# A change to a kernel

A Trainium2 kernel in raw Bass for eight cores. Each change is traced through the code before it is run; then its result is given, and at the end why.

## The inputs

From the reference program:

~~~python
D_MODEL = 1024
BATCH = 8
SEQ = 8192
DEPTH = 2
DEC_BATCH = 8
DEC_SEQ = 4096
PAST_LEN = 128
ATT_GROUPS = ((128, 1), (512, 4), (2048, 16))
ATT_HEADS = 8
ATT_HEAD_DIM = 64
ATT_GROUP_WIDTH = ATT_HEADS * ATT_HEAD_DIM
ATT_QKV_WIDTH = len(ATT_GROUPS) * 3 * ATT_GROUP_WIDTH
ROPE_DIM = ATT_HEAD_DIM // 4
ROPE_THETA = 500000.0
MLSTM_HEADS = 4
MLSTM_QK_DIM = D_MODEL // (2 * MLSTM_HEADS)
MLSTM_V_DIM = D_MODEL // MLSTM_HEADS
MLSTM_CHUNK = 128
MLSTM_IN_WIDTH = 2 * MLSTM_HEADS * MLSTM_QK_DIM + 2 * MLSTM_HEADS * MLSTM_V_DIM + 4 * MLSTM_HEADS
FFN_HIDDEN = int(math.ceil(8 * D_MODEL / 3 / 256)) * 256
N_MIXERS = 2
RMS_EPS = 1e-6
kernel_name = "hybrid_dilated_attn_mlstm_encoder"
def setup_inputs(seed: int = 0) -> dict:
    key = jax.random.key(seed)
    ks = iter(jax.random.split(key, 40))
    nrm = lambda shape, s=1.0: s * jax.random.normal(next(ks), shape, jnp.float32)
    dense = lambda fi, fo, s=1.0: nrm((fi, fo), s * fi ** -0.5)
    gain = lambda n: 1.0 + nrm((n,), 0.02)
    H = MLSTM_HEADS
    b_gates = jnp.concatenate([nrm((H,), 0.1), 3.0 + nrm((H,), 0.5), nrm((H,), 0.1), 3.0 + nrm((H,), 0.5)])
    return {
        "x_prompt": nrm((BATCH, SEQ, D_MODEL)),
        "x_sample": nrm((DEC_BATCH, DEC_SEQ, D_MODEL)),
        "c_prompt": nrm((BATCH, D_MODEL)),
        "c_sample": nrm((DEC_BATCH, D_MODEL)),
        "l0_ada_w": dense(D_MODEL, 6 * D_MODEL, 0.5),
        "l0_ada_b": nrm((6 * D_MODEL,), 0.02),
        "l0_norm1": gain(D_MODEL),
        "l0_attn_w_qkv": dense(D_MODEL, ATT_QKV_WIDTH),
        "l0_attn_w_o": dense(ATT_GROUP_WIDTH, D_MODEL),
        "l0_norm2": gain(D_MODEL),
        "l0_ffn_w_gu": dense(D_MODEL, 2 * FFN_HIDDEN),
        "l0_ffn_w_down": dense(FFN_HIDDEN, D_MODEL),
        "l1_ada_w": dense(D_MODEL, 6 * D_MODEL, 0.5),
        "l1_ada_b": nrm((6 * D_MODEL,), 0.02),
        "l1_norm1": gain(D_MODEL),
        "l1_mlstm_w_in": dense(D_MODEL, MLSTM_IN_WIDTH),
        "l1_mlstm_b_gates": b_gates,
        "l1_mlstm_head_norm": gain(MLSTM_HEADS * MLSTM_V_DIM),
        "l1_mlstm_w_out": dense(MLSTM_HEADS * MLSTM_V_DIM, D_MODEL),
        "l1_norm2": gain(D_MODEL),
        "l1_ffn_w_gu": dense(D_MODEL, 2 * FFN_HIDDEN),
        "l1_ffn_w_down": dense(FFN_HIDDEN, D_MODEL),
        "final_norm": gain(D_MODEL),
    }
~~~

## The kernel

This version passes the check below. Parts that the changes do not touch are left out, as marked.

~~~python
import numpy as np
from contextlib import ExitStack
import concourse.bass as bass
import concourse.mybir as mybir
from concourse.bass_utils import run_bass_kernel_spmd
F32 = mybir.dt.float32
BF16 = mybir.dt.bfloat16
AF = mybir.ActivationFunctionType
ALU = mybir.AluOpType
D = 1024
NK = 8
TT = 512
# ... lines 13 to 17 left out
class Dep:
    __slots__ = ("w", "r", "tw", "we", "tr", "pend", "const")
    def __init__(self):
        self.const = False
        self.w = None
        self.r = {}
        self.tw = 0.0
        self.we = None
        self.tr = {}
        self.pend = []
class V:
    __slots__ = ("ap", "dep")
    def __init__(self, ap, dep):
        self.ap = ap
        self.dep = dep
class Tile(Dep):
    __slots__ = ("h",)
    def __init__(self, h):
        super().__init__()
        self.h = h
# ... lines 38 to 57 left out
class Rec:
    __slots__ = ("eng", "go", "reads", "writes", "dur", "done", "deps")
    def __init__(self, eng, go, reads, writes, dur):
        self.eng = eng
        self.go = go
        self.reads = reads
        self.writes = writes
        self.dur = dur
        self.done = False
        self.deps = list(dict.fromkeys(reads + writes))
LAT = 0.15
class Prog:
    CE = ("pe", "act", "dve", "pool")
    ALLE = ("pe", "act", "dve", "pool", "sp")
    def __init__(self, nc):
        self.nc = nc
        self.es = ExitStack()
        self.esem = {e: self.es.enter_context(nc.semaphore("c_" + e)) for e in self.CE}
        self.cnt = {e: 0 for e in self.CE}
        self.ring = {}
        self.rpos = {}
        self.ruse = {}
        for q, n in (("sp", 28), ("pool", 20), ("act", 2)):
            self.ring[q] = [self.es.enter_context(nc.semaphore(f"d_{q}{i}")) for i in range(n)]
            self.rpos[q] = 0
            for s_ in self.ring[q]:
                self.ruse[s_] = 0
        self.seen = {e: {} for e in self.ALLE}
        self.stream = {e: [] for e in self.ALLE}
        self.nops = 0
        self.vt = {e: 0.0 for e in self.ALLE}
        self.vdma = 0.0
        self.lazy = []
# ... lines 91 to 153 left out
    def run(self, threads):
# ... lines 155 to 215 left out
    def _waits(self, eng, reads, writes, is_dma):
        need = {}
        def add(tok):
# ... lines 219 to 233 left out
        for k, v_ in need.items():
# ... lines 235 to 237 left out
            waits.append((k, v_))
# ... lines 239 to 254 left out
    def _op(self, eng, fn, reads, writes, dur):
# ... lines 256 to 262 left out
        self.stream[eng].append((waits, fn, self.esem[eng], 1))
        self.nops += 1
    def dma(self, q, out, in_, more=(), turn=False, after=(), gates=()):
        reads = [d for d in (in_.dep, *more) if not d.const]
        writes = [out.dep, *gates]
        dur = 0.55 if q == "pool" else 0.1
        after = list(after)
        self.later(q, lambda: self._dma(q, out, in_, reads, writes, dur, turn, after), reads, writes + after, dur)
    def _dma(self, q, out, in_, reads, writes, dur, turn, after):
        t = self._start(q, reads, writes + after) + dur
        self.vt[q] = t
        nb = _n(out) * _ap(out).shape[0] * (2 if _half(out) else 4)
# ... lines 275 to 281 left out
        if use > 0 and self.seen[q].get(sem, 0) < 16 * use:
            self.seen[q][sem] = 16 * use
            waits.append((sem, 16 * use))
# ... lines 285 to 288 left out
        if turn:
            self.stream[q].append((waits, lambda e: e.dma_start_transpose(out=oap, in_=iap), sem, 16))
        else:
            self.stream[q].append((waits, lambda e: e.dma_start(out=oap, in_=iap), sem, 16))
        self.nops += 1
    def barrier(self):
# ... lines 295 to 300 left out
        for e in self.ALLE:
            waits = []
            for k, v_ in toks:
                if self.seen[e].get(k, 0) < v_:
                    self.seen[e][k] = v_
                    waits.append((k, v_))
            if waits:
                self.stream[e].append((waits, None, None, 0))
# ... lines 309 to 337 left out
    def tt(self, eng, out, in0, in1, op, also=()):
        o, a, b = out.ap, in0.ap, in1.ap
        self.op(eng, lambda e: e.tensor_tensor(out=o, in0=a, in1=b, op=op), [in0, in1] + list(also), [out],
                self.cost(eng, out, in0, in1))
# ... lines 342 to 374 left out
        def fn(e, items=items):
# ... lines 376 to 380 left out
        for o, l, r, st, sp_ in items:
# ... lines 382 to 386 left out
        def fn(e, items=items):
# ... lines 388 to 392 left out
class Phase:
    def __init__(self, P, name):
        self.P = P
        self.nc = P.nc
        self.name = name
        self.es = ExitStack()
        self.n = 0
    def __enter__(self):
        return self
    def sb(self, shape, dt):
        self.n += 1
        h = self.es.enter_context(self.nc.sbuf_tensor(f"{self.name}_s{self.n}", list(shape), dt))
        return Tile(h)
    def ps(self, shape, dt=F32):
# ... lines 407 to 415 left out
class Parts:
    def __init__(self, h, n):
        self.h = h
        self.deps = [Dep() for _ in range(n)]
class Carve:
    def __init__(self, t, o=0):
        self.h = t.h
        self.o = o
    def sb(self, shape, dt):
        n = (2 if dt == F32 else 1)
        for k in shape[1:]:
            n *= k
        ap = self.h[0:shape[0], self.o:self.o + n]
        self.o += (n + 31) // 32 * 32
        assert self.o <= self.h.shape[1]
        if dt == F32:
            ap = ap.bitcast(F32)
        if len(shape) == 3:
            ap = ap.rearrange("p (a b) -> p a b", a=shape[1])
        return Tile(ap)
class Ring:
    def __init__(self, items):
        self.items = items
        self.i = 0
    def peek(self):
        return self.items[self.i % len(self.items)]
    def next(self):
        x = self.items[self.i % len(self.items)]
        self.i = (self.i + 1) % len(self.items)
        return x
# ... lines 446 to 472 left out
def build(S0, S1):
    nc = bass.Bass("TRN2", target_bir_lowering=False)
    T = S0 + S1
    NT = T // TT
    NJ = T // 128
    SEG = ((0, S0), (S0, S1))
    def seg_of_row(r0):
        return 0 if r0 < S0 else 1
    def din(name, shape, dt=F32):
        return nc.dram_tensor(name, list(shape), dt, kind="ExternalInput").ap()
    def dscr(name, shape, dt):
        return nc.dram_tensor(name, list(shape), dt, kind="Internal").ap()
# ... lines 485 to 500 left out
    wout_d = din("wout", [D, D])
    yp = nc.dram_tensor("yp", [S0, D], F32, kind="ExternalOutput").ap()
    ys = nc.dram_tensor("ys", [S1, D], F32, kind="ExternalOutput").ap()
    MOD = [dscr(f"MOD{l}", [2, 6 * D], F32) for l in range(2)]
    XA = dscr("XA", [T, D], F32)
    XB = dscr("XB", [T, D], F32)
    QKV = [dscr(f"QKV{g}", [T, 1544], BF16) for g in range(3)]
    OG = [dscr(f"OG{g}", [T, 520], F32) for g in range(3)]
# ... lines 509 to 514 stand in the diff
    HF = dscr("HF", [T, D], F32)
    dIN = Dep()
    dIN.const = True
    dMOD = [[Dep() for _ in range(12)] for _ in range(2)]
    dQ = [[Dep() for _ in range(NJ)] for _ in range(3)]
    P = Prog(nc)
# ... lines 521 to 529 left out
    def load_w(ph, wd, ncols, nk=NK, c0=0, k0=0):
        tiles = []
        for k in range(k0, k0 + nk):
            t = ph.sb([128, ncols], BF16)
            P.dma("pool", t[:], V(wd[k * 128:(k + 1) * 128, c0:c0 + ncols], dIN))
            tiles.append(t)
        return tiles
    def bcast(ap, n):
        return ap.unsqueeze(2).to_broadcast([128, ap.shape[1], n])
    def load_row(t, l, s, which):
        for hf in range(2):
            P.dma("sp", t[:, hf * 512:(hf + 1) * 512],
                  V(MOD[l][s:s + 1, which * D + hf * 512: which * D + (hf + 1) * 512].to_broadcast([128, 512]),
                    dMOD[l][which * 2 + hf]))
# ... lines 544 to 555 stand in the diff
            which = cb // 4
            P.dma("sp", V(aap, adep), V(adaw_d[l][:, cb * 256:(cb + 1) * 256].rearrange("(k p) f -> p k f", p=128), dIN))
            o = 5 * D + 6 * D * l + cb * 256
            P.dma("sp", br[:], V(vrow_d[:, o:o + 256], dIN))
            if which in (1, 4):
                o = (2 * l + (which == 4)) * D + (cb % 4) * 256
                P.dma("sp", gr[:], V(vrow_d[:, o:o + 256], dIN))
            return aap, adep, br, gr
        def gen(self, l, cbs):
            nxt = self.load(l, cbs[0])
            for i, cb in enumerate(cbs):
                aap, adep, br, gr = nxt
                if i + 1 < len(cbs):
# ... lines 569 to 575 stand in the diff
                P.tt("dve", mr[:], V(pap, pr), br[:], ALU.add)
                if cb // 4 in (1, 4):
                    P.stt(mr[:], mr[:], 1.0, gr[:], ALU.add, ALU.mult)
                P.dma("pool", V(MOD[l][:, cb * 256:(cb + 1) * 256], dMOD[l][cb // 2]), mr[:])
    class Norm:
        def __init__(self, ph, rstd, nx=3, nh=2, ntmp=2):
            self.x_r = Ring([ph.sb([128, D], F32) for _ in range(nx)])
            self.tmp_r = Ring([ph.sb([128, D], F32) for _ in range(ntmp)])
            self.h_r = Ring([ph.sb([128, D], BF16) for _ in range(nh)])
            self.ss_r = Ring([ph.sb([128, 2], F32) for _ in range(4)])
            self.a = ph.sb([128, D], F32)
            self.sh = ph.sb([128, D], F32)
            self.rstd = rstd
# ... lines 589 to 608 left out
    class ResAdd:
        def __init__(self, ring):
            self.t_r = ring
# ... lines 612 to 640 left out
    class A2:
        def __init__(self, ph, s_, o, pc, nb, npe=3):
            self.pc, self.nb = pc, nb
            self.v_r = Ring([Parts(ph.sb([128, pc + 1, 520], BF16).h, 3) for _ in range(nb)])
            self.qT_r = Ring([ph.sb([128, 4, pc * 128], BF16) for _ in range(nb)])
            self.kT_r = Ring([Parts(ph.sb([128, 4, (pc + 1) * 128], BF16).h, 3) for _ in range(nb)])
            self.pe_r = Ring([ph.sb([128, 4, 256], BF16) for _ in range(npe)])
            self.pt_r = Ring([ph.sb([128, 8, 256], BF16) for _ in range(4)])
            self.os_r = Ring([ph.sb([128, 2, 260], F32) for _ in range(2)])
            self.s_, self.o = Ring(s_), Ring(o)
            self.ctx = {}
# ... lines 652 to 654 left out
        def deps(self, g, r0, n, d):
            return dQ[g][r0 // 128:(r0 + d * (n - 1)) // 128 + 1]
        def issue_loads(self, pc):
# ... lines 658 to 661 left out
            NQT = L // 128
            qT, kT, v = self.qT_r.next(), self.kT_r.next(), self.v_r.next()
# ... lines 664 to 667 left out
            def kv(r, n, i, u, half):
# ... lines 669 to 690 left out
        def threads(self, pieces, made=None, more=None):
            self.nprep = self.nsc = self.npv = 0
            self.free = set()
            self.pts = {}
            self.n = len(pieces)
            return [self.pv(pieces), self.score(pieces), self.prep(pieces, made, more)]
        def prep(self, pieces, made, more):
            for i, pc in enumerate(pieces):
                yield lambda: self.npv >= i - self.nb + 1
                if made is not None:
                    s, g, p, n0, nq = pc
                    soff, S = SEG[s]
                    d = GROUPS[g][1]
                    last = soff + p + d * min(128 * (n0 + nq) + 63, S // d - 1)
                    yield lambda: made(last) or not more()
                    if not more():
                        self.n = i
                        return
                self.issue_loads(pc)
                self.nprep = i + 1
        def score(self, pieces):
            G_ = 0
            for i, pc in enumerate(pieces):
# ... lines 714 to 717 left out
                v, qT, kT, nq, NQT = self.ctx[pc]
                for u in range(nq + 1):
# ... lines 720 to 729 left out
                    for q in range(2):
                        yield kT.deps + [qT], [self.s_]
                        sx = self.s_.next()
                        items = []
                        for ci in range(2):
                            c = 2 * q + ci
                            for hh in range(2):
                                pr = slice(hh * 64, (hh + 1) * 64)
# ... lines 738 to 747 left out
        def pv(self, pieces):
            for i, pc in enumerate(pieces):
# ... lines 750 to 755 left out
                v, qT, kT, nq, NQT = self.ctx[pc]
                for n in range(nq):
                    yield lambda: (i, n + 1) in self.pts
                    osb = self.os_r.next()
                    two = [self.pts[i, n], self.pts[i, n + 1]]
                    for hv in range(2):
                        yield [two[0][0], two[1][0]] + v.deps, [self.o]
                        o = self.o.next()
                        items = []
# ... lines 765 to 785 left out
    wo_t, wout_t = [], []
    def mem_gu(l, q, mem):
        wgq[l][q] = [mem.sb([128, 2, (JQ[q + 1] - JQ[q]) * 128], BF16) for _ in range(NK)]
    def load_gu(l, q, old=()):
# ... lines 790 to 794 left out
    with Phase(P, "a") as ph:
# ... lines 796 to 800 left out
        nm = Norm(ph, "exp", nx=2, ntmp=1)
# ... lines 802 to 805 left out
        sps = ph.ps([128, 2, 512], F32)
        qk_r = Ring([[ph.ps([128, 512], F32) for _ in range(2)]])
        v_r = Ring([ph.ps([128, 512], F32)])
        ops_ = ph.ps([128, 512], F32)
        a2 = A2(ph, [sps, ph.ps([128, 2, 512], F32)], [ops_], 4, 2)
        cv = Carve(pre)
        awt = []
# ... lines 813 to 823 stand in the diff
        for st in st_r.items:
            P.memset("pool", V(st.h[:, 1024:1544].rearrange("p (h c) -> p h c", c=65)[:, :, 64:65], st.deps[2]), 1.0)
        xs = {}
        ctx = {}
        def ld(t):
            x = nm.x_r.next()
            cs = cs_r.next()
            P.dma("sp", x[:], V(xin[t * 128:(t + 1) * 128, :], dIN))
            P.dma("sp", cs[:], V(rope_d[t * 128:(t + 1) * 128, :], dIN))
            xs[t] = (x, cs)
        cnt = {"prep": 0, "main": 0, "ada": 0}
        def prep():
            for t in range(NJ):
                yield lambda: cnt["main"] >= t - 1
                if t not in xs:
                    ld(t)
                if t + 1 < NJ:
                    ld(t + 1)
                x, cs = xs.pop(t)
                if t * 128 in (0, S0):
                    nm.rows(0, 0, seg_of_row(t * 128))
                hT = hT_r.next()
                ctx[t] = (hT, cs)
                nm.go(x, hT.h[:], hT)
                cnt["prep"] = t + 1
        def main():
            for t in range(NJ):
# ... lines 851 to 854 left out
                for g in range(3):
                    qk = qk_r.next()
                    vv = v_r.next()
                    st = st_r.next()
# ... lines 859 to 873 left out
                    for c, e, op in ((0, 8, ALU.subtract), (8, 0, ALU.add)):
                        P.tt("dve", V(o4[:, :, :, c:c + 8], st.deps[0]), V(a4[:, :, :, c:c + 8], ra_),
                             V(b4[:, :, :, e:e + 8], rb_), op, also=[st.deps[1]])
# ... lines 877 to 880 left out
                    P.copy("act", V(st.h[:, 1024:1544].rearrange("p (h c) -> p h c", c=65)[:, :, 0:64], st.deps[2]),
                           V(vv.h[:].rearrange("p (h c) -> p h c", c=64), vv))
                    P.dma("pool", V(QKV[g][t * 128:(t + 1) * 128, :], dQ[g][t]), V(st.h[:], st.deps[0]), st.deps[1:])
                cnt["main"] = t + 1
# ... lines 885 to 890 stand in the diff
            yield lambda: cnt["ada"] >= 1
            yield from prep()
        pieces = all_pieces()
# ... lines 894 to 900 stand in the diff
                P.dma("pool", t[:], V(wo_d[k * 128:(k + 1) * 128, :], dIN), after=old)
                wo_t.append(t)
            mem_gu(0, 0, cv)
            load_gu(0, 0, old)
        cnt["att"] = 0
        P.run([prep_after(), ada_all(), attend(),
               *a2.threads(pieces, lambda r: cnt["att"] and cnt["main"] > r // 128, lambda: cnt["main"] < NJ), main()])
# ... lines 908 to 910 left out
    def f1_phase(l, reg):
        fa = l == 0
        nkc = 4 if fa else 8
        XI = xin if fa else XB
        wdt = None
        with Phase(P, f"f1_{l}") as ph:
            wot = wo_t if fa else wout_t
# ... lines 918 to 929 stand in the diff
                mem_gu(l, q, mems[q])
            gt1 = (ph if fa else cpre).sb([128, D], F32)
# ... lines 932 to 942 stand in the diff
                a2 = A2(Carve(reg), [ph.ps([128, 2, 512], F32)], [ph.ps([128, 512], F32)], 2, 2, 2)
                sides = a2.threads(split(pieces, 2), lambda r: cnt["h"] >= 4, lambda: True)
                tord = list(range(NT))
            else:
                hng = cpre.sb([128, D], F32)
                P.dma("sp", hng[:], V(hn_d, dIN))
                P.ts("dve", hng[:], hng[:], 0.5, ALU.mult)
                og_r = Ring([[ph.sb([128, D], F32) for _ in range(2)] for _ in range(1)])
                s4_r = Ring([ph.sb([128, 8], F32) for _ in range(2)])
                chain = Chain(ph, Ring([ph.ps([128, 4, 128], F32)]), Ring([ph.ps([128, 1, 512], F32)]),
# ... lines 953 to 971 stand in the diff
                    if b not in gate:
                        gate[b] = Dep()
                        more, gates = dOG[b], [gate[b]]
                    else:
                        more = [gate[b]]
                for t_, src in zip(og, OG if fa else (HF, SO)):
# ... lines 978 to 984 stand in the diff
                rd = rd_r.next()
                a3 = og[0].h[:].rearrange("p (h c) -> p h c", c=65)
                P.recip(V(rd.h[:].unsqueeze(2), rd), V(a3[:, :, 64:65], og[0]))
                P.tt("dve", V(ytm.h[:].rearrange("p (h c) -> p h c", c=64), ytm), V(a3[:, :, 0:64], og[0]),
# ... lines 989 to 998 stand in the diff
                P.stt(so[:], so[:], 1.0, hng[:], ALU.add, ALU.mult)
                P.ts("dve", s4[:, 0:4], s4[:, 0:4], 1.0 / 256, ALU.mult, EPS, ALU.add)
                P.tt("pool", s4[:, 4:8], s4[:, 0:4], V(nhalf.h[:].to_broadcast([128, 4]), nhalf), ALU.pow)
                for h in range(4):
                    hs_ = slice(h * 256, (h + 1) * 256)
# ... lines 1004 to 1030 stand in the diff
                        for c0 in range(0, nkc, 4):
                            if c0:
                                yield [yT] + wot, [pso]
                            P.mm([(pso.h[:], yT.h[:, c, :], wot[c].h[:, hf * 512:(hf + 1) * 512],
                                   c == 0, c == nkc - 1) for c in range(c0, c0 + 4)], [yT] + wot, [pso])
                        t = nm.tmp_r.next()
                        cols = slice(hf * 512, (hf + 1) * 512)
                        P.tt("dve", t[:, cols], pso[:], gt1[:, cols], ALU.mult)
                        P.tt("dve", x[:, cols], x[:, cols], t[:, cols], ALU.add)
                    P.dma("pool", V(XA[j * 128:(j + 1) * 128, :], Dep()), x[:])
                    hx[n] = x
                    cnt["r"] = n + 1
            def norm():
                for n in range(NJ):
                    j = jord[n]
                    tt, jj = j // 4, j % 4
                    yield lambda: cnt["r"] > n and cnt["main"] >= n // 4 - 1
                    s = seg_of_row(j * 128)
                    if n == 0 or s != seg_of_row(jord[n - 1] * 128):
                        nm.rows(l, 1, s)
                    if n % 4 == 0:
                        ctx[tt] = hT_r.next()
                    hT = ctx[tt]
                    nm.go(hx.pop(n), hT.h[:, :, jj * 128:(jj + 1) * 128], hT.deps[jj])
                    cnt["h"] = n + 1
            def unit(tt, jf):
# ... lines 1057 to 1064 left out
                for o in (0, 1):
# ... lines 1066 to 1073 left out
                    if o == 0:
                        if easy:
                            P.act(sa[:], dst[:], AF.Silu)
                        else:
                            P.act(sa[:], dst[:], AF.Tanh, scale=0.5)
                            P.stt(sa[:], sa[:], 1.0, dst[:], ALU.add, ALU.mult)
# ... lines 1080 to 1084 left out
                P.dma("pool", V(MT[jf * 128:(jf + 1) * 128, tt * TT:(tt + 1) * TT], Dep()), mt[:])
            def main():
                for i in range(0, NT):
# ... lines 1088 to 1094 stand in the diff
                                    cnt["main"] = e + 1
                    elif i > 1:
                        yield lambda: cnt["h"] >= 4 * i + 4
                        for jf in range(NJF):
                            yield from unit(tord[i], jf)
                        cnt["main"] = i + 1
            def down():
                yield lambda: a2.npv >= a2.n
                cv = Carve(reg)
                old = a2.all_deps()
                for k in range(NJF):
                    t = cv.sb([128, D], BF16)
                    P.dma("pool", t[:], V(wdn_d[l][k * 128:(k + 1) * 128, :], dIN), after=old)
                    wdt.append(t)
# ... lines 1109 to 1115 stand in the diff
            cnt["r"] = 0
            wdt = []
            if fa:
# ... lines 1119 to 1125 stand in the diff
            many = 1
            if len(wdt) < NJF:
                k0 = len(wdt)
                many = 3
                wdt = wdt + load_w(Carve(reg, k0 * D), wdn_d[l], D, nk=NJF - k0, k0=k0)
            mT_r = Ring([Parts(ph.sb([128, NJF, TT], BF16).h, 4) for _ in range(2)])
            nx = 3 if last else 4
            x_r = Ring([ph.sb([128, D], F32) for _ in range(nx)])
# ... lines 1134 to 1137 left out
            threads = [] if extra is None else [extra(ph, cnt)]
            if not last:
                nm = Norm(ph, "pow", nx=0, nh=2, ntmp=0)
# ... lines 1141 to 1157 left out
            def post(j, x):
# ... lines 1159 to 1164 left out
                r0 = j * 128
# ... lines 1166 to 1201 left out
            def main():
# ... lines 1203 to 1228 left out
    def ada1(ph, cnt):
        aw = [ph.sb([128, 8, 256], F32) for _ in range(2)]
        ada = Ada(ph, [(t.h[:], t) for t in aw], [ph.ps([128, 512], F32)])
# ... lines 1232 to 1236 left out
    class Held:
        def __init__(self, q, k, v, kT, gd, deps):
            self.q, self.k, self.v, self.kT, self.gd = q, k, v, kT, gd
            self.qd, self.kd, self.vd, self.kTd, self.gdd = deps
        def g(self, c0, c1):
            return V(self.gd[:, c0:c1], self.gdd)
    class Chain:
        def __init__(self, ph, s_, u_, c_, hp):
            self.hp = hp
            self.chat = [ph.sb([128, 257], F32) for _ in range(4)]
            self.cbf = [ph.sb([128, 257], BF16) for _ in range(4)]
            self.at_r = Ring([ph.sb([128, 4, 128], BF16) for _ in range(2)])
            self.u_r = Ring([ph.sb([128, 4, 257], F32) for _ in range(2)])
# ... lines 1250 to 1264 stand in the diff
            for dr, s in jobs:
# ... lines 1266 to 1288 stand in the diff
                yield [x.kTd, x.qd], [self.s_]
                sp_ = self.s_.next()
                P.mm([(sp_.h[:, h, :], x.kT[:, h, :], x.q[:, h, :], True, True) for h in range(4)], [x.kTd, x.qd], [sp_])
                at = self.at_r.next()
                msk = m01.h[:, c[0] * 128:(c[0] + 1) * 128].unsqueeze(1).to_broadcast([128, 4, 128])
                P.tt("dve", at[:], sp_[:], V(msk, m01), ALU.mult)
# ... lines 1295 to 1305 stand in the diff
                        P.memset("pool", self.cbf[h][:], 0.0)
                at = self.ats.pop(n)
                x = self.held.pop(n)
                us = self.u_r.next()
                rr = self.rr_r.next()
                for p_ in range(4 // hp):
                    rd = [at, x.vd, x.qd] + self.cbf[hp * p_:hp * p_ + hp]
                    yield [x.kd, x.vd], [self.c_]
                    pc = self.c_.next()
                    P.mm([(pc.h[:, b, 0:257], x.k[:, (hp * p_ + b) * 128:(hp * p_ + b + 1) * 128],
# ... lines 1316 to 1326 left out
                    items = []
                    for b in range(hp):
                        h = hp * p_ + b
                        va = x.v[:, h * 257:(h + 1) * 257]
                        items.append((pu.h[:, b, 0:257], at.h[:, h, :], va, True, False))
                        items.append((pu.h[:, b, 0:257], x.q[:, h, :], self.cbf[h].h[:], False, True))
                    P.mm(items, rd, [pu])
                    P.copy("act", us[:, hp * p_:hp * p_ + hp, :], pu[:, :, 0:257])
                    for b in range(hp):
                        h = hp * p_ + b
                        P.act(self.cbf[h][:], self.chat[h][:], AF.Copy, scale=x.g(8 + dr * 4 + h, 9 + dr * 4 + h))
                P.act(V(rr.h[:, 0:4].unsqueeze(2), rr), us[:, :, 256:257], AF.Abs)
# ... lines 1339 to 1350 stand in the diff
        cpre = Carve(pre)
        wi = [cpre.sb([128, 3088], BF16) for _ in range(5)] + [ph.sb([128, 3088], BF16) for _ in range(3)]
        def load_wi():
            for k in range(NK):
                P.dma("pool", wi[k][:], V(win_d[k * 128:(k + 1) * 128, :], dIN))
        f2_phase(0, False, ada1, wdt0, load_wi)
        uneg = ph.sb([128, 384], F32)
        P.dma("pool", uneg[:], V(uneg_d, dIN))
# ... lines 1359 to 1369 left out
        gd_r = Ring([ph.sb([128, 4, 16], F32) for _ in range(3)])
        mmr = Ring([ph.ps([128, 512], F32) for _ in range(3)])
        s_r = Ring([ph.ps([128, 4, 128], F32)])
        u_r = Ring([ph.ps([128, 2, 512], F32)])
        c_r = Ring([ph.ps([128, 2, 512], F32)])
        for kv in kv_r.items:
            P.memset("pool", V(kv.h[:, 1024:2052].rearrange("p (h c) -> p h c", c=257)[:, :, 256:257], kv.deps[2]), 1.0)
# ... lines 1377 to 1383 stand in the diff
                hT = hT_r.next()
                for jj in range(0, 4, 2):
                    P.dma("sp", hT[:, jj:jj + 2], V(HT[4 * tt + jj:4 * tt + jj + 2].rearrange("j p (k t) -> p j k t", k=NK), dIN))
                ctx[tt] = hT
        def main():
            for tt in range(NT):
                yield lambda: tt in ctx and ch.nu >= 4 * tt - 6
                hT = ctx.pop(tt)
                gt, ll, aa, ea, gd = gt_r.next(), ll_r.next(), a_r.next(), ea_r.next(), gd_r.next()
# ... lines 1393 to 1408 left out
                    P.mm([(t.h[:], lhs(k), rhs(k), False, k == NK - 1) for k in range(4, 8)], [hT] + wi, [t])
                    return t
                qs = q_r.next()
# ... lines 1412 to 1418 stand in the diff
                P.mm([(pbv[:, 0], uneg.h[:, 0:128], ll.h[:, :, 0:4], True, True),
                      (pbv[:, 1], uneg.h[:, 128:256], ll.h[:, :, 4:8], True, True),
                      (pbv[:, 2], uneg.h[:, 256:384], ll.h[:, :, 0:4], True, True),
# ... lines 1422 to 1426 left out
                for dd in range(2):
                    P.tt("dve", aa[:, :, dd * 4:dd * 4 + 4], V(gi[:, dd, :, 0, :], gt), V(pbv[:, dd], pbs), ALU.subtract)
# ... lines 1429 to 1435 stand in the diff
                    yield lambda: ch.nu >= n - NB + 1
                    kv = kv_r.next()
                    kT = kT_r.next()
                    pk = yield from mm8(lambda k: hT.h[:, j, k, :], lambda k: wi[k].h[:, 512:1024])
                    for dd in range(2):
                        P.stt(V(kv.h[:, dd * 512:(dd + 1) * 512].rearrange("p (h c) -> p h c", h=4), kv.deps[dd]),
                              V(pk.h[:].rearrange("p (h c) -> p h c", h=4), pk), KS,
                              V(bcast(ea.h[:, j, dd * 4:dd * 4 + 4], 128), ea), ALU.mult, ALU.mult)
                        if dd == 0:
                            P.dma("sp", kT[:], V(kv.h[:, 0:512], kv.deps[0]), turn=True)
                    for b in range(2):
# ... lines 1447 to 1453 stand in the diff
                    for b in range(2):
                        po = yield from mm8(lambda k: hT.h[:, j, k, :], lambda k: wi[k].h[:, 2048 + b * 512:2560 + b * 512])
                        P.copy("act", so[:, b * 512:(b + 1) * 512], po[:])
                    P.dma("pool", V(SO[r0:r0 + 128, :], Dep()), so[:])
# ... lines 1458 to 1466 stand in the diff
    P.flush()
    return nc, P
_CACHE = {}
def make_in_maps(inp, S0, S1, cores):
    c = host_consts()
    rope = np.concatenate([rope_table(S0), rope_table(S1)], axis=0)
# ... lines 1473 to 1489 left out
    for i in cores:
        xp = np.asarray(inp["x_prompt"][i], np.float32)[:S0]
        xs = np.asarray(inp["x_sample"][i], np.float32)[:S1]
# ... lines 1493 to 1500 left out
def kernel(**inputs):
    S0, S1 = 8192, 4096
# ... lines 1503 to 1511 left out
~~~

## The check

Each version is built for the chip and then run in the instruction-level simulator with its race detector on. The run must end, and the outputs must be finite and agree with the reference within bounds. A version can fail by a data race, a semaphore race, a deadlock, NaN or inf, wrong values, a read of memory that it has not written, or a refusal by the build. The simulator fills memory that was never written with NaN and refuses most reads of bytes that still belong to an earlier tile. The race detector takes semaphore waits and drains, with what follows from them, as order. Queue order serves between TensorE's matmuls and transposes, except in the row-tile case below; on another engine it does not order a compute instruction's write after an earlier compute instruction's read, whatever the distance. It also counts as data races, when nothing orders them, two engines on one PSUM bank and 32-partition quadrant, reads included; two matmuls from different row tiles of one tiling mode into one bank and quadrant; and two Pool instructions in which different Q7 cores both read or both write the same 16 partitions, the cores being counted from each operand's start partition. A wait on an engine's compute instruction covers its earlier compute instructions. Most reads of SBUF or PSUM bytes last written under another tensor's name are refused, padding included.

## Change 1, to the kernel above

~~~diff
--- before.py
+++ after.py
@@ -509,6 +509,8 @@
     MT = dscr("MT", [FFN, T], BF16)
     QT1 = dscr("QT1", [512, T], BF16)
     KV1 = dscr("KV1", [T, 1540], BF16)
+    ST = dscr("ST", [128, 1028], F32)
+    SB = dscr("SB", [128, 1028], BF16)
     HT = dscr("HT", [NJ, 128, D], BF16)
     SO = dscr("SO", [T, D], F32)
     GD = dscr("GD", [T, 16], F32)
@@ -544,12 +546,12 @@
     def load_vrow(t, idx):
         P.dma("sp", t[:], V(vrow_d[0:1, idx * D:(idx + 1) * D].to_broadcast([128, D]), dIN))
     class Ada:
-        def __init__(self, ph, aw_tiles, prow_tiles):
+        def __init__(self, ph, aw_tiles, prow_tiles, nm=1):
             self.aw = Ring(aw_tiles)
             self.prow = Ring(prow_tiles)
             self.br = Ring([ph.sb([2, 256], F32) for _ in range(2)])
             self.gr = Ring([ph.sb([2, 256], F32) for _ in range(2)])
-            self.mr = Ring([ph.sb([2, 256], F32)])
+            self.mr = Ring([ph.sb([2, 256], F32) for _ in range(nm)])
         def load(self, l, cb):
             aap, adep = self.aw.next()
             br, gr = self.br.next(), self.gr.next()
@@ -569,7 +571,7 @@
                     nxt = self.load(l, cbs[i + 1])
                 pr = self.prow.next()
                 mr = self.mr.next()
-                pap = pr.h[0:2, 0:256]
+                pap = (pr.h[:, 0, :] if len(pr.h.shape) == 3 else pr.h)[0:2, 0:256]
                 for k0 in range(0, 8, 2):
                     yield [adep, sc], [pr]
                     P.mm([(pap, sc.h[:, k, :], aap[:, k, :], k == 0, k == 7) for k in range(k0, k0 + 2)], [adep, sc], [pr])
@@ -813,11 +815,12 @@
         for _ in range(2):
             t = cv.sb([128, 8, 256], F32)
             awt.append((t.h, t))
-        ada = Ada(ph, awt, [ops_])
+        ada = Ada(cv, awt, [ops_, sps], 3)
         g0 = ada.gen(0, list(range(8)))
-        for g in range(3):
+        def load_qkv(g):
             for k in range(NK):
                 P.dma("pool", wq[g][k][:], V(wqkv_d[k * 128:(k + 1) * 128, g * 1536:(g + 1) * 1536], dIN))
+        load_qkv(0)
         P.dma("pool", amask[:], V(amask_d, dIN))
         P.dma("pool", m01[:], V(m01_d, dIN))
         P.dma("pool", bgt[:], V(bg_d, dIN))
@@ -885,6 +888,8 @@
         def ada_all():
             yield from g0
             cnt["ada"] = 1
+            load_qkv(1)
+            load_qkv(2)
             yield from ada.gen(0, list(range(8, 24)))
             cnt["ada"] = 2
         def prep_after():
@@ -894,7 +899,7 @@
         def attend():
             yield lambda: cnt["ada"] == 2 and cnt["main"] >= 4
             cnt["att"] = 1
-            old = [t for _, t in awt]
+            old = [t for _, t in awt] + ada.br.items + ada.gr.items + ada.mr.items
             cv = Carve(pre)
             for k in range(4):
                 t = cv.sb([128, D], BF16)
@@ -918,12 +923,7 @@
             if fa:
                 mems = [None, ph, ph, ph]
             else:
-                cv = Carve(reg)
                 cpre = Carve(pre)
-                for k in range(nkc):
-                    t = cv.sb([128, D], BF16)
-                    P.dma("pool", t[:], V(wout_d[k * 128:(k + 1) * 128, :], dIN))
-                    wot.append(t)
                 mems = [None, cpre, ph, ph]
             nm = Norm(ph, "pow", nx=2, nh=2, ntmp=1)
             for q in range(1, 4):
@@ -932,11 +932,12 @@
             hT_r = Ring([Parts(ph.sb([128, NK, TT], BF16).h, 4) for _ in range(2)])
             sa_r = Ring([ph.sb([128, TT], F32) for _ in range(2 if fa else 1)])
             mt_r = Ring([ph.sb([128, TT], BF16) for _ in range(3)])
-            yT_r = Ring([ph.sb([128, nkc, 128], BF16) for _ in range(2 if fa else 1)])
-            ytm_r = Ring([ph.sb([128, nkc * 128], BF16) for _ in range(1)])
+            two = (ph, ph if fa else Carve(reg, 8 * D))
+            yT_r = Ring([m.sb([128, nkc, 128], BF16) for m in two])
+            ytm_r = Ring([m.sb([128, nkc * 128], BF16) for m in two])
             ab_r = Ring([ph.ps([128, TT], F32) for _ in range(4)])
             pso_r = Ring([ph.ps([128, 512], F32)])
-            cnt = {"y": 0, "h": 0, "main": 0}
+            cnt = {"y": 0, "h": 0, "main": 0, "w": 0}
             if fa:
                 og_r = Ring([[ph.sb([128, 520], F32) for _ in range(3)] for _ in range(1)])
                 rd_r = Ring([ph.sb([128, 8], F32) for _ in range(2)])
@@ -953,19 +954,19 @@
                               Ring([ph.ps([128, 1, 512], F32)]), 1)
                 chain.rings(ph, 3)
                 chain.room = lambda n: cnt["y"] >= n - 1
-                sides = chain.threads([(1, 0), (1, 1)], True)
+                chain.save(False)
+                sides = chain.threads([(1, 0), (1, 1)], True, HEAD)
                 tord = list(range(S0 // TT - 1, -1, -1)) + list(range(NT - 1, S0 // TT - 1, -1))
             jord = [tt * 4 + jj for tt in tord for jj in (range(4) if fa else range(3, -1, -1))]
             xs = {}
+            yts = {}
             hx = {}
             ctx = {}
             gate = {}
             def ld(n):
                 j = jord[n]
-                x = nm.x_r.next()
                 og = og_r.next()
                 r = slice(j * 128, (j + 1) * 128)
-                P.dma("sp", x[:], V(XI[r, :], dIN))
                 more, gates = (), ()
                 if fa:
                     b = blk_of(j * 128)
@@ -978,7 +979,7 @@
                     P.dma("sp", t_[:], V(src[r, :], dIN), more, gates=gates)
                     if gates:
                         more, gates = [gate[b]], ()
-                xs[n] = (x, og)
+                xs[n] = og
             def mix_a(og, ytm, n):
                 P.tt("dve", og[0][:], og[0][:], og[1][:], ALU.add)
                 P.tt("dve", og[0][:], og[0][:], og[2][:], ALU.add)
@@ -989,10 +990,10 @@
                      V(bcast(rd.h[:], 64), rd), ALU.mult)
             def mix_b(og, ytm, n):
                 hf, so = og
-                hb = chain.outs.pop(n)
                 s4 = s4_r.next()
                 h4 = hf.h[:].rearrange("p (h c) -> p h c", h=4)
-                P.tt("dve", V(h4, hf), V(h4, hf), hb[:, :, 0:256], ALU.add)
+                if n >= HEAD:
+                    P.tt("dve", V(h4, hf), V(h4, hf), chain.outs.pop(n)[:, :, 0:256], ALU.add)
                 P.act(so[:], so[:], AF.Tanh, scale=0.5)
                 for h in range(4):
                     P.act(ytm[:, h * 256:(h + 1) * 256], hf[:, h * 256:(h + 1) * 256], AF.Square, accum_out=s4[:, h:h + 1])
@@ -1004,27 +1005,35 @@
                     P.stt(ytm[:, hs_], hf[:, hs_], s4[:, 4 + h:5 + h], so[:, hs_], ALU.mult, ALU.mult)
             def weights():
                 for q in range(1, 4):
-                    yield lambda: cnt["h"] >= 2 + 2 * q
+                    yield lambda: cnt["h"] >= min(3 + 2 * q, 8)
                     load_gu(l, q)
+                    cnt["w"] = q
             def loader():
                 for n in range(NJ):
-                    yield lambda: cnt["h"] >= n - 1 and cnt["y"] >= n
+                    yield lambda: cnt["y"] >= n - len(og_r.items) + 1
                     if fa:
                         yield lambda: ablk[blk_of(jord[n] * 128)] == 0
                     ld(n)
-            def front():
+            def mixer():
                 for n in range(NJ):
-                    j = jord[n]
-                    yield lambda: n in xs and (fa or n in chain.outs)
-                    s = seg_of_row(j * 128)
-                    if n == 0 or s != seg_of_row(jord[n - 1] * 128):
-                        load_row(gt1, l, s, 2)
-                    x, og = xs.pop(n)
+                    yield lambda: n in xs and (fa or n < HEAD or n in chain.outs) and cnt["r"] >= n - 1
+                    og = xs.pop(n)
                     ytm = ytm_r.next()
                     yT = yT_r.next()
                     (mix_a if fa else mix_b)(og, ytm, n)
                     P.dma("sp", yT[:], ytm[:], turn=True)
+                    yts[n] = yT
                     cnt["y"] = n + 1
+            def front():
+                for n in range(NJ):
+                    j = jord[n]
+                    yield lambda: n in yts and cnt["h"] >= n - 1
+                    s = seg_of_row(j * 128)
+                    if n == 0 or s != seg_of_row(jord[n - 1] * 128):
+                        load_row(gt1, l, s, 2)
+                    yT = yts.pop(n)
+                    x = nm.x_r.next()
+                    P.dma("sp", x[:], V(XI[j * 128:(j + 1) * 128, :], dIN))
                     for hf in range(2):
                         yield [yT] + wot, [pso_r]
                         pso = pso_r.next()
@@ -1088,7 +1097,7 @@
                     if i == 0:
                         for q in range(4):
                             for e in range(2):
-                                yield lambda: cnt["h"] >= 4 * e + 4
+                                yield lambda: cnt["h"] >= 4 * e + 4 and cnt["w"] >= q
                                 for jf in range(JQ[q], JQ[q + 1]):
                                     yield from unit(tord[e], jf)
                                 if q == 3:
@@ -1109,7 +1118,7 @@
             def down_head():
                 yield lambda: cnt["r"] == NJ
                 cv = Carve(reg)
-                for k in range(10):
+                for k in range(8):
                     t = cv.sb([128, D], BF16)
                     P.dma("pool", t[:], V(wdn_d[l][k * 128:(k + 1) * 128, :], dIN), after=wot)
                     wdt.append(t)
@@ -1119,7 +1128,7 @@
                 sides.append(down())
             else:
                 sides.append(down_head())
-            P.run([weights(), loader(), norm(), front()] + sides + [main()])
+            P.run([weights(), loader(), norm(), front(), mixer()] + sides + [main()])
         return wdt
     def f2_phase(l, last, extra=None, wdt=None, wnext=None):
         with Phase(P, f"f2_{l}") as ph:
@@ -1250,15 +1259,25 @@
             self.rr_r = Ring([ph.sb([128, 8], F32) for _ in range(2)])
             self.s_, self.u_, self.c_ = s_, u_, c_
             self.outs = {}
+            self.sum = None
             self.room = lambda n: True
+            self.begin = lambda: True
         def rings(self, ph, nb):
             self.qT_r = Ring([ph.sb([128, 4, 128], BF16) for _ in range(nb)])
             self.k_r = Ring([ph.sb([128, 512], BF16) for _ in range(nb)])
             self.v_r = Ring([ph.sb([128, 1028], BF16) for _ in range(nb)])
             self.gd_r = Ring([ph.sb([128, 16], F32) for _ in range(nb + 1)])
             self.kT_r = Ring([ph.sb([128, 4, 128], BF16) for _ in range(nb)])
-        def threads(self, jobs, loads=None):
-            self.ns = self.nu = 0
+        def save(self, out):
+            for h in range(4):
+                for buf, st in ((self.chat[h], ST), (self.cbf[h], SB)):
+                    d = V(st[:, h * 257:(h + 1) * 257], Dep())
+                    if out:
+                        P.dma("pool", d, buf[:])
+                    else:
+                        P.dma("sp", buf[:], d)
+        def threads(self, jobs, loads=None, skip=0, stop=None):
+            self.ns = self.nu = skip
             self.held = {}
             self.ats = {}
             ch = []
@@ -1266,23 +1285,34 @@
                 soff, S = SEG[s]
                 order = list(range(S // 128)) if dr == 0 else list(range(S // 128 - 1, -1, -1))
                 ch += [(dr, i == 0, soff + j * 128) for i, j in enumerate(order)]
+            self.skip, self.prev = skip, None
+            ch = ch[:stop]
             return [self.cell(ch), self.score(ch)] + ([self.loader(ch)] if loads else [])
         def load(self, n, c):
             dr, first, r0 = c
             qT, k, v, gd, kT = self.qT_r.next(), self.k_r.next(), self.v_r.next(), self.gd_r.next(), self.kT_r.next()
-            P.dma("sp", qT[:], V(QT1[:, r0:r0 + 128].rearrange("(h p) t -> p h t", p=128), dIN))
-            P.dma("sp", kT[:], V(KV1[r0:r0 + 128, 0:512], dIN), turn=True)
-            P.dma("sp", k[:], V(KV1[r0:r0 + 128, 0:512], dIN))
-            P.dma("sp", v[:], V(KV1[r0:r0 + 128, 512:1540], dIN))
-            P.dma("sp", gd[:], V(GD[r0:r0 + 128, :], dIN))
+            P.dma("sp", qT[:], V(QT1[:, r0:r0 + 128].rearrange("(h p) t -> p h t", p=128), dQT[r0 // TT]))
+            P.dma("sp", kT[:], V(KV1[r0:r0 + 128, 0:512], dKV[r0 // 128]), turn=True)
+            P.dma("sp", k[:], V(KV1[r0:r0 + 128, 0:512], dKV[r0 // 128]))
+            P.dma("sp", v[:], V(KV1[r0:r0 + 128, 512:1540], dKV[r0 // 128]))
+            P.dma("sp", gd[:], V(GD[r0:r0 + 128, :], dGQ[r0 // TT]))
             self.held[n] = Held(qT.h[:], k.h[:], v.h[:], kT.h[:], gd.h[:], (qT, k, v, kT, gd))
         def loader(self, ch):
             nb = len(self.k_r.items)
+            if self.skip:
+                dr, first, r0 = ch[self.skip - 1]
+                gd = self.gd_r.next()
+                P.dma("sp", gd[:], V(GD[r0:r0 + 128, :], dGQ[r0 // TT]))
+                self.prev = Held(None, None, None, None, gd.h[:], (None, None, None, None, gd))
             for n, c in enumerate(ch):
-                yield lambda: self.nu >= n - nb + 1
+                if n < self.skip:
+                    continue
+                yield lambda: self.begin() and self.nu >= n - nb + 1
                 self.load(n, c)
         def score(self, ch):
             for n, c in enumerate(ch):
+                if n < self.skip:
+                    continue
                 yield lambda: self.nu >= n - 1
                 yield lambda: n in self.held
                 x = self.held[n]
@@ -1295,11 +1325,15 @@
                 self.ats[n] = at
                 self.ns = n + 1
         def cell(self, ch):
+            hp = self.hp
             prev = None
-            hp = self.hp
             for n, c in enumerate(ch):
+                if n < self.skip:
+                    continue
                 dr, first, r0 = c
                 yield lambda: self.ns > n and self.room(n)
+                if n == self.skip and n:
+                    prev = self.prev
                 if first:
                     prev = None
                     for h in range(4):
@@ -1339,12 +1373,22 @@
                 P.tt("dve", rr[:, 0:4], rr[:, 0:4], x.g(dr * 4, dr * 4 + 4), ALU.max)
                 P.recip(rr[:, 4:8], rr[:, 0:4])
                 P.tt("pool", us[:, :, 0:256], us[:, :, 0:256], V(bcast(rr.h[:, 4:8], 256), rr), ALU.mult)
+                hv = HF[r0:r0 + 128, :].rearrange("p (h c) -> p h c", h=4)
                 if dr == 0:
-                    P.dma("pool", V(HF[r0:r0 + 128, :].rearrange("p (h c) -> p h c", h=4), Dep()), us[:, :, 0:256])
+                    P.dma("pool", V(hv, dHF[r0 // 128]), us[:, :, 0:256])
+                elif self.sum is not None:
+                    P.dma("sp", self.sum[:], V(hv, dHF[r0 // 128]))
+                    P.tt("dve", self.sum[:], self.sum[:], us[:, :, 0:256], ALU.add)
+                    P.dma("pool", V(hv, dHF[r0 // 128]), self.sum[:])
                 else:
                     self.outs[n] = us
                 prev = x
                 self.nu = n + 1
+    HEAD = 8
+    dKV = [Dep() for _ in range(NJ)]
+    dGQ = [Dep() for _ in range(NT)]
+    dQT = [Dep() for _ in range(NT)]
+    dHF = [Dep() for _ in range(NJ)]
     reg = G.sb([128, NJF * D], BF16)
     with Phase(P, "b") as ph:
         wdt0 = f1_phase(0, reg)
@@ -1377,7 +1421,11 @@
         ctx = {}
         KS = float(128 ** -0.5)
         cnt = {"main": 0}
-        ch = Chain(Carve(reg), s_r, u_r, c_r, 2)
+        ch = Chain(ph, s_r, u_r, c_r, 2)
+        cb = Chain(ph, s_r, u_r, c_r, 2)
+        cb.rings(ph, 2)
+        cb.sum = ph.sb([128, 4, 256], F32)
+        cb.begin = lambda: cnt["main"] >= S0 // TT + 1 and ch.nu >= S0 // 128
         def prep():
             for tt in range(NT):
                 yield lambda: cnt["main"] >= tt - 1
@@ -1412,7 +1460,7 @@
                 for c in range(4):
                     pf = yield from mm8(lambda k: wi[k].h[:, c * 128:(c + 1) * 128], lambda k: hT.h[:, :, k, :])
                     P.copy("act", qs[:, c, :], pf[:])
-                P.dma("pool", V(QT1[:, tt * TT:(tt + 1) * TT].rearrange("(h p) t -> p h t", p=128), Dep()), qs[:])
+                P.dma("pool", V(QT1[:, tt * TT:(tt + 1) * TT].rearrange("(h p) t -> p h t", p=128), dQT[tt]), qs[:])
                 yield [ll, uneg], [mmr]
                 pb = mmr.next()
                 pbv = pb.h[:, 0:64].rearrange("p (z j h) -> p z j h", z=4, j=4)
@@ -1429,7 +1477,7 @@
                     P.act(gd[:, :, dd * 4:dd * 4 + 4], V(pbv[:, dd], pbs), AF.Exp, scale=-1.0)
                     P.act(gd[:, :, 8 + dd * 4:12 + dd * 4], V(pbv[:, 2 + dd], pbs), AF.Exp)
                 P.act(ea[:], aa[:], AF.Exp)
-                P.dma("pool", V(GD[tt * TT:(tt + 1) * TT, :].rearrange("(j p) c -> p j c", p=128), Dep()), gd[:])
+                P.dma("pool", V(GD[tt * TT:(tt + 1) * TT, :].rearrange("(j p) c -> p j c", p=128), dGQ[tt]), gd[:])
                 for j in range(4):
                     r0 = tt * TT + j * 128
                     n = tt * 4 + j
@@ -1447,7 +1495,7 @@
                         pv = yield from mm8(lambda k: hT.h[:, j, k, :], lambda k: wi[k].h[:, 1024 + b * 512:1536 + b * 512])
                         P.copy("dve", V(kv.h[:, 1024 + b * 514:1024 + (b + 1) * 514].rearrange("p (h c) -> p h c", c=257)[:, :, 0:256], kv.deps[2]),
                                V(pv.h[:].rearrange("p (h c) -> p h c", c=256), pv))
-                    P.dma("pool", V(KV1[r0:r0 + 128, :], Dep()), V(kv.h[:, 512:2052], kv.deps[1]), [kv.deps[2]])
+                    P.dma("pool", V(KV1[r0:r0 + 128, :], dKV[r0 // 128]), V(kv.h[:, 512:2052], kv.deps[1]), [kv.deps[2]])
                     ch.held[n] = Held(qs.h[:, :, j * 128:(j + 1) * 128], kv.h[:, 0:512], kv.h[:, 1024:2052], kT.h[:], gd.h[:, j, :],
                                       (qs, kv.deps[0], kv.deps[2], kT, gd))
                     so = so_r.next()
@@ -1458,9 +1506,17 @@
                 cnt["main"] = tt + 1
         def guw():
             yield lambda: cnt["main"] >= NT - 8
+            cv = Carve(reg)
+            for k in range(8):
+                t = cv.sb([128, D], BF16)
+                P.dma("pool", t[:], V(wout_d[k * 128:(k + 1) * 128, :], dIN))
+                wout_t.append(t)
             mem_gu(1, 0, Carve(reg, 10240))
             load_gu(1, 0)
-        P.run([*ch.threads([(0, 0), (0, 1)]), prep(), main(), guw()])
+        def tail():
+            yield lambda: cb.nu >= HEAD
+            cb.save(True)
+        P.run([*ch.threads([(0, 0), (0, 1)]), *cb.threads([(1, 0)], True, 0, HEAD), prep(), main(), guw(), tail()])
     wdt1 = f1_phase(1, reg)
     f2_phase(1, True, None, wdt1)
     P.barrier()
~~~

### Trace

1. The hunks, in order.
 - DRAM scratch `ST` (F32) and `SB` (BF16), both [128, 1028].
 - `Ada`: `nm` output tiles in `mr`; `pap` handles a three-dimensional PSUM tile.
 - Phase a: Ada's small tiles move to `pre`, its PSUM ring becomes `ops_`, `sps`, and the loads of `wq[1]`, `wq[2]` move after `g0`. `old` grows.
 - `f1_phase`: the `wout` loads leave; two slots for `yT` and `ytm`; `front` is split into `mixer` and `front`; `cnt["w"]` is added; `down_head` loads 8 tiles instead of 10.
 - `Chain`: `save`, `skip`, `stop`, `begin`, `sum`, and real Deps on the scratch tensors.
 - Phase b: `ch` moves from `reg` to `ph`; a second chain `cb` runs the first `HEAD = 8` backward chunks; `guw` loads `wout`; `tail` saves the state.

2. Ada in `pre`. The two weight tiles take 2·8·256·2 = 8192 bf16 elements. Seven [2, 256] F32 tiles (`br` 2, `gr` 2, `mr` 3) take 512 each, so the carve ends at 11776. `pre` also holds five [128, 3088] tiles, 15440 elements, so it fits. Does `attend` overwrite live bytes? Its loads carry `after=old`, and `old` now includes `ada.br.items + ada.gr.items + ada.mr.items`. That includes the pool DMA out of `mr`. Closed.

3. Ada's PSUM. `pr.h[:, 0, :]` of `sps` is one bank, cut to [0:2, 0:256]. The accumulation spans yields, so another user of the tile could intervene. The only printed other users are the `a2` threads, whose `prep` waits on `cnt["att"] and ...`, set after `cnt["ada"] == 2`. The escape `not more()` needs `cnt["main"]` at NJ. That leads only to a return. Once attention starts, the shared tile Dep orders TensorE's write after DVE's read of `pap`.

4. Late `wq`. Is a matmul on `wq[1]` recorded before its load? `prep_after` waits for `cnt["ada"] >= 1`; `ada_all` sets that and calls both loads with no yield between. `main` needs `prep`, so the loads are recorded first.

5. `f1` liveness. `loader` needs `y >= n` with one `og` slot; `mixer` needs `r >= n-1`; `front` needs `h >= n-1`; `norm` needs `r > n` and `main >= n//4 - 1`.
 - n=0 passes every test. `norm` runs through n=7 with `main` at 0.
 - `weights` asks for h of 5, 7, 8, so `w` reaches 3 at h=8 without `main`. `main` needs h=8 for e=1 at q=0, then w of 1, 2, 3, and sets `main` to 1, which frees n=8. No cycle.
 - At the last n, `y`, `h` and `r` reach NJ and `down_head` passes.

6. Slots in `f1`. `yT` slot n%2 is rewritten by mixer n after `r >= n-1`, so front n-2 has recorded all its reads, even those beyond its yields. `nm.x_r` has two slots; front n takes one after norm n-2, which popped that x. `ytm` is used in one stretch and its transpose read is tracked. `cnt["r"] = 0` stands before `P.run`. All transposes visible here go through `"sp"`, one stream, so the two-stream corruption described in the Trainium skill's DMA page does not arise.

7. `reg` in `f1_1`. `wout` holds 0..8191, the second `yT` 8192..9215, the second `ytm` 9216..10239, and the first gate/up quarter starts at 10240. They abut without overlap. `down_head` rewrites only 0..8191, `after=wot`, once `cnt["r"] == NJ`. The next phase takes `k0 = 8` and carves from `8*D`: 14 tiles, up to 22528, which is 22·1024. `guw` writes `reg` during phase b, but `ch` and `cb` are both in `ph`, so no chain state lies beneath `wout`.

8. Coverage of `cb`. The job (1, 0) with `stop = 8` gives, for S0 = 8192, chunks 63 down to 56. `jord` for the backward layer begins with the same rows, so n < 8 in `mix_b` matches. `begin` requires main ≥ 17 and `ch.nu >= 64`, so QT1, KV1, GD and HF writes for these rows are already recorded, and the new `dQT`, `dKV`, `dGQ`, `dHF` make the loads wait for them. KV1 columns 0:512 are `kv` columns 512:1024, the backward keys, as dr=1 needs.

9. HF sum. The read of `hv` follows the forward DMA through `dHF`; DVE adds `us` (scaled by Pool, tracked); the pool DMA writes back under `dHF`. The next load of `self.sum` waits for that DMA's read. All operands are F32, in SBUF or DRAM, so engines and queues are legal. In `f1_1`, n < 8 uses HF alone; n ≥ 8 adds `chain.outs`. Each row gets its backward part once.

10. State handover. After chunk 7, `cbf` equals `chat` scaled by that chunk's own columns 8+. Resuming needs `chat`, `cbf` and the previous gate tile. `tail` saves the first two after `nu >= 8`; nothing in `cb` writes them afterwards. `self.prev` reloads GD for `ch[7]`. Widths agree: 4·257 = 1028, F32 to `ST`, BF16 to `SB`. `first` is false at n=8, so nothing is reset. `save` uses fresh Deps: does anything order the reload after the store? The earlier HF and GD stores also had fresh Deps and were read across this same phase boundary. Those cross-phase reads require a boundary wait covering pool DMAs, though its lines are left out. The new names are written in full before being read.

11. Rings on resume. Gate slot 0 holds `prev`; chunks 8, 9, 10 take slots 1 to 3; chunk 11 retakes slot 0 after `nu >= 9`, when cell 8 has used it. `cell` 8 waits for `ns > 8`, which needs `held[8]`, which follows `self.prev`. Room asks y ≥ 7, and mixers 0..7 need no chain. In `cb`, gate slots number 3 with loads when `nu >= n-1`; the slot reused belongs to chunk n-3, dead by then.

12. Shared PSUM rings in phase b. `score` takes `s_`, multiplies and reads with no yield, so two chains cannot interleave there. `cell` takes `c_` and `u_`; the `pu` matmul and copy are adjacent. The `c_` tile is consumed in lines left out (1316 to 1326). If a yield stood before its read, the other chain could retake it; that cannot be judged from the print.

13. Space in phase b. Per chain: 4112 + 2056 + 2048 + 8224 + 64 = 16504 bytes. Two chains, about 10.4 KB of `cb` rings and 4 KB of `sum` add about 47 KB to `ph`. Other tiles are left out, so the total cannot be formed. PSUM is unchanged: 3 + 1 + 2 + 2 banks.

14. Weighing. No fault follows from the printed lines. The riskiest new access is the reload of the chain state together with `prev`; `if n == self.skip and n: prev = self.prev` and the GD reload close its values, and the phase boundary closes its order. What remains is unseen: the `c_` consumer and the SBUF total. The forecast is a pass.

Verdict before the run: it passes the check (chance of passing: 79 in 100).

### Result

The version passed the check.

## Why change 1 passed

A near version read memory that it had not written, or went out of bounds:

~~~text
RuntimeError: Attempt to read data for sbuf tensor f1_0_s28 (id: 109) accessed memory that's potentially conflicting with
  - a_s47 (line 404, 
~~~

From that version to this one:

~~~diff
--- before.py
+++ after.py
@@ -547,10 +547,10 @@
         P.dma("sp", t[:], V(vrow_d[0:1, idx * D:(idx + 1) * D].to_broadcast([128, D]), dIN))
     class Ada:
-        def __init__(self, ph, aw_tiles, prow_tiles):
+        def __init__(self, ph, aw_tiles, prow_tiles, nm=1):
             self.aw = Ring(aw_tiles)
             self.prow = Ring(prow_tiles)
             self.br = Ring([ph.sb([2, 256], F32) for _ in range(2)])
             self.gr = Ring([ph.sb([2, 256], F32) for _ in range(2)])
-            self.mr = Ring([ph.sb([2, 256], F32)])
+            self.mr = Ring([ph.sb([2, 256], F32) for _ in range(nm)])
         def load(self, l, cb):
             aap, adep = self.aw.next()
@@ -572,5 +572,5 @@
                 pr = self.prow.next()
                 mr = self.mr.next()
-                pap = pr.h[0:2, 0:256]
+                pap = (pr.h[:, 0, :] if len(pr.h.shape) == 3 else pr.h)[0:2, 0:256]
                 for k0 in range(0, 8, 2):
                     yield [adep, sc], [pr]
@@ -816,5 +816,5 @@
             t = cv.sb([128, 8, 256], F32)
             awt.append((t.h, t))
-        ada = Ada(ph, awt, [ops_])
+        ada = Ada(cv, awt, [ops_, sps], 3)
         g0 = ada.gen(0, list(range(8)))
         def load_qkv(g):
@@ -900,5 +900,5 @@
             yield lambda: cnt["ada"] == 2 and cnt["main"] >= 4
             cnt["att"] = 1
-            old = [t for _, t in awt]
+            old = [t for _, t in awt] + ada.br.items + ada.gr.items + ada.mr.items
             cv = Carve(pre)
             for k in range(4):
@@ -938,5 +938,5 @@
             ab_r = Ring([ph.ps([128, TT], F32) for _ in range(4)])
             pso_r = Ring([ph.ps([128, 512], F32)])
-            cnt = {"y": 0, "h": 0, "main": 0}
+            cnt = {"y": 0, "h": 0, "main": 0, "w": 0}
             if fa:
                 og_r = Ring([[ph.sb([128, 520], F32) for _ in range(3)] for _ in range(1)])
@@ -1006,6 +1006,7 @@
             def weights():
                 for q in range(1, 4):
-                    yield lambda: cnt["h"] >= 3 * q
+                    yield lambda: cnt["h"] >= min(3 + 2 * q, 8)
                     load_gu(l, q)
+                    cnt["w"] = q
             def loader():
                 for n in range(NJ):
@@ -1097,5 +1098,5 @@
                         for q in range(4):
                             for e in range(2):
-                                yield lambda: cnt["h"] >= 4 * e + 4
+                                yield lambda: cnt["h"] >= 4 * e + 4 and cnt["w"] >= q
                                 for jf in range(JQ[q], JQ[q + 1]):
                                     yield from unit(tord[e], jf)
~~~

The tight place is the load of the last gate/up quarter in `f1_phase`. `main` uses quarters 0 to 3 for tiles e = 0 and 1 and sets `cnt["main"] = 1` only after quarter 3, e = 0. `norm` cannot do n = 8 before that, since it asks `cnt["main"] >= n // 4 - 1`, so `h` stops at 8.

The near version loaded quarter q at `cnt["h"] >= 3 * q`, i.e. at 3, 6 and 9. The 9 needs `main` at 1, so the load of quarter 3 always came after its first reader. `main` did not test for it.

The message fits: in `f1_0`, the printed part of Norm takes 2 + 1 + 2 + 4 + 1 + 1 = 11 tiles, then quarters of 8: 12–19, 20–27, 28–35. `f1_0_s28` is the first tile of quarter 3 (given no further tile in Norm's left-out lines). Its bytes were last written as `a_s47`.

Here `min(3 + 2 * q, 8)` gives 5, 7, 8, all reachable with `main` at 0. `cnt["w"] >= q` makes `main` wait for the load to be recorded, after which the tile's Dep orders it. The original's `2 + 2 * q` gave 4, 6, 8, also within 8. The rule is the message's: most reads of SBUF or PSUM bytes last written under another name are refused.

The trace in hindsight. The forecast was right. Step 5 came nearest: it found that `weights` asks for 5, 7, 8 and that `w` reaches 3 without `main`. It used this only against deadlock, and did not say that a threshold of 9 would leave quarter 3 unloaded at its first read. Step 14 ranked the chain-state reload as riskiest instead. Step 10 (boundary wait), step 12 (`c_` consumer) and step 13 (space total) rested on left-out lines; the pass settles all three for the build and simulator, while the chip is not run.

To carry over. When a weight load is gated by a progress counter, check that its threshold is reachable before the first reader's own progress is needed, and that the reader waits for that load to be recorded.
